# A change to a kernel

A Trainium2 kernel in raw Bass. Each change is traced through the code before it is run; then its result is given, and at the end why.

## The inputs

From the reference program:

~~~python
D_MODEL = 1024
BATCH = 1
SEQ = 256
DEPTH = 2
HEAD_DIM = 64
A_HEADS = 8
A_KV_HEADS = 2
B_GROUPS = ((128, 1), (512, 4), (2048, 16))
B_HEADS_PER_GROUP = 4
B_HEADS = len(B_GROUPS) * B_HEADS_PER_GROUP
GRID_W = 64
ROPE_THETA = 10000.0
Q_BLOCK = 128
N_EXPERTS = 16
N_GROUPS = 4
EXPERTS_PER_GROUP = N_EXPERTS // N_GROUPS
TOP_K = 2
D_EXPERT = 256
LN_EPS = 1e-5
RMS_EPS = 1e-6
DN_ALPHA = (2.0 * DEPTH) ** 0.25
DN_BETA = (8.0 * DEPTH) ** -0.25
A_Q = A_HEADS * HEAD_DIM
A_KV = A_KV_HEADS * HEAD_DIM
B_W = B_HEADS * HEAD_DIM
B_OUT = B_HEADS_PER_GROUP * HEAD_DIM
N_IN = A_Q + 2 * A_KV + 3 * B_W + 2 * D_MODEL
IN_SPLITS = (A_Q, A_Q + A_KV, A_Q + 2 * A_KV, A_Q + 2 * A_KV + B_W,
             A_Q + 2 * A_KV + 2 * B_W, A_Q + 2 * A_KV + 3 * B_W)
CHUNK = 64
N_A_LAYERS = max(1, DEPTH // 2)
N_B_LAYERS = DEPTH - N_A_LAYERS
GLA_HEADS = 4
GLA_DK = D_MODEL // 2 // GLA_HEADS
GLA_DV = D_MODEL // GLA_HEADS
GLA_GATE_RANK = 16
GLA_GATE_TAU = 16.0
DIFF_HEADS = 8
def setup_inputs(seed=0):
    out = dict(first_inputs(seed))
    for name, value in second_inputs(seed + 1).items():
        if name != "x":
            out[name + "_2"] = value
    return out
def setup_inputs(seed=0):
    import zlib
    import numpy as np
    out = dict(_drawn_inputs(seed))
    spreads = {}
    factors = {'b_ada': 3.032,
     'q_norm_g': 8.0,
     'k_norm_g': 8.0,
     'a_b_gate_2': 4.058,
     'a_g_norm_2': 7.878,
     'b_lam_k1_2': 2.88,
     'b_lam_q2_2': 64.0,
     'b_lam_k2_2': 200.0,
     'b_g_sub_2': 22.014,
     'moe_b_group_2': 7.162,
     'moe_b_router_2': 8.0}
    for name, (base, spread) in spreads.items():
        noise = np.random.default_rng([zlib.crc32(name.encode()), seed]).standard_normal(out[name].shape)
        drawn = base * np.exp(spread * noise) if base else spread * noise
        out[name] = jnp.asarray(drawn.astype(out[name].dtype))
    for name, factor in factors.items():
        out[name] = (out[name] * factor).astype(out[name].dtype)
    return out
~~~

## The kernel

This version passes the check below. Parts that the changes do not touch are left out, as marked.

~~~python
import math
from contextlib import ExitStack
import numpy as np
import concourse.bass as bass
from concourse import mybir
F32 = mybir.dt.float32
F32R = mybir.dt.float32r
BF16 = mybir.dt.bfloat16
I32 = mybir.dt.int32
ALU = mybir.AluOpType
ACT = mybir.ActivationFunctionType
AX = mybir.AxisListType.X
# ... lines 13 to 16 left out
KD = D // P
# ... lines 18 to 23 left out
NE = 16
# ... lines 25 to 47 left out
MOE_SLOTS_2 = NE * 3
# ... lines 49 to 62 left out
SLOTS = {}
N_SLOTS = 0
for _name, _n in (
# ... lines 66 to 69 left out
    + [("gla_in", 6), ("gla_out", 2), ("moe2", MOE_SLOTS_2), ("v", 1), ("kvq", 1), ("kvq_rest", 3), ("v_rest", 1), ("diff_out", 2), ("moe3", MOE_SLOTS_2)]
):
    SLOTS[_name] = N_SLOTS
# ... lines 73 to 102 left out
def in_slot(l, b):
    return SLOTS[f"in{l}"] + b + sum(x < b for x in ADA_BEHIND_IN[l])
# ... lines 105 to 113 left out
MOE_NAMES = ("moe0", "moe1", "moe2", "moe3")
def pair_slots(fc):
    return fc + fc // 2
# ... lines 117 to 133 left out
OPEN = {RING: ((SLOTS["moe0"] + 2, SLOTS["in1"]), (SLOTS["moe1"] + 2, N_SLOTS)),
        RING + 1: ((SLOTS["moe0"] + 2, SLOTS["in1"]), (SLOTS["moe1"] + 2, SLOTS["gla_in"]),
                   (SLOTS["moe2"] + 7, SLOTS["v"]), (SLOTS["moe3"] + 7, N_SLOTS)),
        RING + 2: ((SLOTS["gla_in"] + 3, N_SLOTS),),
        RING + 3: ((0, SLOTS["ada0_0"]),),
        RING + 4: ((SLOTS["gla_out"], N_SLOTS),)}
BANKS = RING + len(OPEN)
# ... lines 141 to 154 left out
RING_BANK, RING_ROUND = ring_order()
def first_of_span(s):
    b = RING_BANK[s]
    for first, end in OPEN.get(b, ()):
        if first <= s < end:
            return b not in RING_BANK[first:s]
    return False
def last_in_bank(s):
    return max(q for q in range(s) if RING_BANK[q] == RING_BANK[s])
def nth_round(s):
    return RING_ROUND[s]
def build(nc, x, consts, vecs, cols, rows, ln_vecs, stream, rel_rows, out):
    with ExitStack() as ctx:
# ... lines 168 to 287 left out
        work = [ctx.enter_context(nc.psum_tensor(f"work{i}", [P, W], F32)) for i in range(4)]
# ... lines 289 to 291 left out
        slot_loaded = [sem(f"slot_loaded{i}") for i in range(BANKS)]
# ... lines 293 to 312 left out
        logit_ready, comb_ready = sem("logit_ready"), sem("comb_ready")
# ... lines 314 to 317 left out
        counted, counts_read = sem("counted"), sem("counts_read")
# ... lines 319 to 321 left out
        sel_ready, gathered, xg_by_act, xg_by_dve = (
            sem(n) for n in ("sel_ready", "gathered", "xg_by_act", "xg_by_dve"))
# ... lines 324 to 345 left out
        def slot(s):
            return ring[RING_BANK[s]]
        FREED_BY_JOB = {}
        def slot_free(s):
            if s in FREED_BY_JOB:
                return FREED_BY_JOB[s]
            b = RING_BANK[s]
            return slot_used[b], sum(RING_BANK[q] == b and q not in FREED_BY_JOB for q in range(s + 1))
        @block.gpsimd
        def _(pool):
# ... lines 356 to 363 left out
            pool.wait_ge(slot_loaded[RING_BANK[3]], 16 * nth_round(3))
# ... lines 365 to 370 left out
            pool.wait_ge(slot_loaded[RING_BANK[5]], 16 * nth_round(5))
            pool.dma_start(vec_early, bass.AP(vecs.tensor, 0, [[0, P], [1, N_EARLY_VECS]])).then_inc(tables_loaded, 16)
            pool.dma_start(vec[:, :], bass.AP(vecs.tensor, N_EARLY_VECS, [[0, P], [1, N_VECS - N_EARLY_VECS]]))\
                .then_inc(tables_loaded, 16)
            pool.dma_start(cst[:, N_EARLY:CONST["spare"][0]], consts[:, N_EARLY:CONST["spare"][0]]).then_inc(tables_loaded, 16)
            load_ln(0)
            n_chain, n_done = [0], [0]
            def ada(l, i):
                s = SLOTS[f"ada{i}_{l}"]
                n = ada_before(l) + ada_index(l, i)
                pool.wait_ge(slot_loaded[RING_BANK[s]], 16 * nth_round(s))
                a = ada_acc[:, (n % 2) * W:(n % 2 + 1) * W]
                w = slot(s)[:, :]
                by_k = w.rearrange("p (k n) -> p k n", k=KD)
                pool.tensor_tensor(by_k, by_k, silu_c[:, :, None].to_broadcast([P, KD, W]), ALU.mult).then_inc(pool_chain, 1)
                for half in (SLOT // 2, SLOT // 4):
                    pool.wait_ge(pool_chain, n_chain[0] + 1)
                    n_chain[0] += 1
                    pool.tensor_tensor(w[:, 0:half], w[:, 0:half], w[:, half:2 * half], ALU.add).then_inc(pool_chain, 1)
                n_chain[0] += 1
                pool.wait_ge(pool_chain, n_chain[0])
                pool.wait_ge(ada_used, n - 1)
                layer, piece = ADA_IN_MIXER[l][ada_index(l, i)]
                late = piece in ADA_LATE
                done, count = (pool_chain, n_chain) if late else (ada_by_pool, n_done)
                pool.tensor_tensor(a, w[:, 0:W], w[:, W:2 * W], ALU.add).then_inc(done, 1)
                count[0] += 1
                pool.wait_ge(done, count[0])
                if late:
                    i = ADA_LATE.index(piece)
                    row_at = slice(96 * i, 96 * i + 1)
                    pool.wait_ge(rows_loaded, 16 * 7)
                    pool.tensor_tensor(a[row_at, :], a[row_at, :], early[row_at, layer * W:(layer + 1) * W], ALU.add)\
                        .then_inc(pool_chain, 1)
                    n_chain[0] += 1
                    pool.wait_ge(pool_chain, n_chain[0])
                    pool.tensor_copy(LATE_HI[:, i, :], a).then_inc(pool_chain, 1)
                    n_chain[0] += 1
                    pool.wait_ge(pool_chain, n_chain[0])
                    pool.tensor_tensor(ada_lo[:, (n % 2) * W:(n % 2 + 1) * W], a, LATE_HI[:, i, :], ALU.subtract).then_inc(ada_by_pool, 1)
                    n_done[0] += 1
                    pool.wait_ge(ada_by_pool, n_done[0])
                pool.memset(scrap[:, n:n + 1], 0.0).then_inc(slot_used[RING_BANK[s]], 1)
            def low_part(number):
                pool.wait_ge(x_hi_ready, TT * number + 1)
                pool.tensor_tensor(X_LO[:, 0, :], XN[:, 0, :], X_HI[:, 0, :], ALU.subtract).then_inc(x_lo_ready, 1)
            pool.wait_ge(act_chain, 1)
            for l in range(DEPTH):
                for i in range(ADA_BY_DVE[l], len(ADA_IN_MIXER[l]) - len(ADA_BEHIND_IN[l])):
                    ada(l, i)
                low_part(l)
# ... lines 422 to 432 stand in the diff
            C = Counts()
            J = Jobs()
            acc_groups = [0]
            pe.wait_ge(first_loaded, 16 * N_FIRST)
            pe.wait_ge(consts_set, 2)
            transposed_jobs = []
            def part_transposed(k):
                if transposed_jobs and k % 2 == 0:
                    pe.wait_ge(*transposed_jobs.pop(0))
            def natural(dst, src, w, c0, n, t, last=None, ks=range(KD)):
                for k in ks:
                    part_transposed(k)
                    ins = pe.matmul(dst, src[:, k, t * P:(t + 1) * P], w[:, k, c0:c0 + n],
                                    start=k == 0, stop=k == KD - 1)
                if last is not None:
                    ins.then_inc(last, 1)
            def natural_by_parity(dst, w, c0, n, r, last=None):
                tokens = HT.rearrange("p k (i r) -> p k r i", r=2)
                for k in range(KD):
                    ins = pe.matmul(dst, tokens[:, k, r, :], w[:, k, c0:c0 + n], start=k == 0, stop=k == KD - 1)
                if last is not None:
                    ins.then_inc(last, 1)
            def flipped(dst, src, w, c0, last=None, ks=KD, k0=0, n=P):
                for k in range(ks):
                    part_transposed(k)
                    ins = pe.matmul(dst, w[:, k, c0:c0 + n], src[:, k0 + k, :], start=k == 0, stop=k == ks - 1)
                if last is not None:
                    ins.then_inc(last, 1)
                return ins
            def begin():
                j = J.take()
                if j >= 4:
                    pe.wait_ge(bank_drained[j % 4], nth(j - 4))
                return j, work[j % 4], bank_filled[j % 4]
            def weights(s):
                pe.wait_ge(slot_loaded[RING_BANK[s]], 16 * nth_round(s))
                return slot(s)[:, :].rearrange("p (k n) -> p k n", k=KD)
            def flip_tokens(t, banks=None):
                for half in range(2):
                    pe.wait_ge(xn_ready, C.seen(xn_ready))
                    bank = banks[half] if banks else acc[t + 2 * half]
                    for k in range(4):
                        c = (4 * half + k) * P
                        ins = pe.transpose(bank[:, k * P:(k + 1) * P], XN[:, t, c:c + P], ident)
                    ins.then_inc(xt_flipped, 1)
            def flip_rows(t, half, ready):
                sums, count = ready
                pe.wait_ge(sums, count + 2 * t + half + 1)
# ... lines 481 to 504 left out
            def project_out(name, src, ready, columns, sum_rows=False):
                for t in range(TT):
                    for n in range(2):
                        w = weights(SLOTS[name] + n)
                        if t:
# ... lines 510 to 519 left out
                            release_by_sum(SLOTS[name] + n, 2 * t + n + 1)
# ... lines 521 to 529 left out
                    if k % 4 == 0:
                        pe.wait_ge(raw_taken, C.seen(raw_taken))
                    g = 32 * (k % 4)
                    ins = pe.matmul(work[0][g:g + 32, t * P:(t + 1) * P], ROUTE_W[:, k, :], HT[:, k, t * P:(t + 1) * P],
                                    start=k < 4, stop=k >= 4)
                ins.then_inc(parts_summed, 1)
            def fold_part(n, t):
                pe.wait_ge(parts_by_act, C.seen(parts_by_act))
                pe.matmul(work[1 + t][:, 0:n], PARTS[:, t * P:(t + 1) * P], const("fold")[:, 0:n],
                          start=True, stop=True).then_inc(logits_summed, 1)
            def route_logits(n, ready, between=None):
                flip_rows(1, 1, ready)
                route_part(1)
                fold_part(n, 1)
                if between is not None:
                    between()
            def wait_acc_free():
                if acc_groups[0]:
                    pe.wait_ge(acc_drained, 4 * acc_groups[0])
            def moe(number, fc):
                rest = REST[number]
                s0, per_pair = SLOTS[MOE_NAMES[number]], pair_slots(fc)
                ks = KD // fc
                before_pairs, before_jobs = PAIRS * number, 8 * number
                pe.wait_ge(chosen_ready, C.seen(chosen_ready))
                pe.wait_ge(tables_loaded, 16 * 3)
                pe.wait_ge(consts_set, 3)
                bank = work[2]
                pe.matmul(bank[:, 0:2 * NE], before_h[:, :], chosen_h[:, :], start=True, stop=False)
                pe.matmul(bank[:, NE:2 * NE], ones_h[:, :], CHOSEN[:, 0, :], start=False, stop=True).then_inc(counted, 1)
                pe.matmul(work[1][:, 0:NE], ones_h[:, :], CHOSEN[:, 0, :], start=True, stop=False)
                pe.matmul(work[1][:, 0:NE], ones_h[:, :], CHOSEN[:, 1, :], start=False, stop=True).then_inc(counted, 1)
                if number < DEPTH:
                    pe.wait_ge(late_drained, len(ADA_LATE) * (number + 1))
                def gather(double, kk, bank):
                    pe.wait_ge(sel_ready, 4 * number + double + 1)
                    parts = [(x_part, t) for x_part in (X_HI, X_LO) for t in range(TT)]
                    steps = [(k, n) for k in range(2) for n in range(4)]
                    first = double == 0 and kk == 0
                    if first:
                        steps = [(k, n) for k in range(2) for n in range(3)] + [(k, 3) for k in range(2)]
                    for i, (k, n) in enumerate(steps):
                        if first and i == 6:
                            pe.wait_ge(x_lo_ready, TT * (number + 1))
                        x_part, t = parts[n]
                        c = (2 * kk + k) * P
                        ins = pe.matmul(bank[:, k * 4 * CAP:(k + 1) * 4 * CAP], x_part[:, t, c:c + P],
                                        SEL[:, t, double * 4 * CAP:(double + 1) * 4 * CAP], start=n == 0 and not (first and k), stop=n == 3 and (k == 1 or not first))
# ... lines 578 to 587 stand in the diff
                    pe.wait_ge(xg_by_dve, n)
                def up(p):
                    banks = [work[0], work[3 if p % 2 else 1]]
                    tokens = XG[p // 2 % 2]
                    if 0 < p < PAIRS - 1:
                        wait_gathered(p)
                    if p % 2:
                        pe.wait_ge(back_ready, 4 * number + p // 2 + 1)
# ... lines 596 to 614 stand in the diff
                                    ins = pe.matmul(banks[half][e * CAP:(e + 1) * CAP, :], tokens[:, k, at:at + CAP],
                                                    w[:, kk, e, half * W:(half + 1) * W], start=k == 0, stop=k == KD - 1)
                        ins.then_inc(slot_used[RING_BANK[s]], 1)
                def spread_places(b):
                    for i in range(2):
                        for t in range(TT):
                            at = (2 * b + i) * 2 * CAP
                            ins = pe.transpose(work[3][:, i * T + t * P:i * T + (t + 1) * P],
                                               SEL_F[:, t, at:at + 2 * CAP], ident)
                    ins.then_inc(place_spread, 1)
                def sum_combs(first, last, bank):
                    for p in range(first, last):
                        for t in range(TT):
                            ins = pe.matmul(bank[:, p * 2 * NE:(p + 1) * 2 * NE], SEL[:, t, p * 2 * CAP:(p + 1) * 2 * CAP],
                                            COMB_PARTS[:, t, :], start=t == 0, stop=t == TT - 1)
                    ins.then_inc(comb_summed, 1)
                def flip_act(p):
                    pe.wait_ge(act_ready, before_pairs + p + 1)
                    for f in range(fc):
                        ins = pe.transpose(work[0][:, f * P:(f + 1) * P], ACTS[:, f * P:(f + 1) * P], ident)
                    ins.then_inc(act_flipped, 1)
                def scatter(p, ns=range(2)):
                    for n in ns:
                        pe.wait_ge(y_lo_ready, 2 * (before_pairs + p) + n + 1)
                        for t in range(TT):
                            for part in (Y_HI, Y_LO):
                                ins = pe.matmul(acc[2 * n + t][:, :], BACK[:, p, t * P:(t + 1) * P], part[:, n, :],
                                                start=p == 0 and part is Y_HI, stop=p == PAIRS - 1 and part is Y_LO)
                            if p == PAIRS - 1:
                                ins.then_inc(acc_filled, 1)
                def down(p):
                    banks = [work[3], work[2]] if p % 2 else [work[1], work[2]]
                    if p < PAIRS - 2:
                        wait_gathered(p + 1)
                    if p % 2 == 0:
                        spread_places(p // 2)
                    pe.wait_ge(act_t_ready, before_pairs + p + 1)
                    if p == 1:
                        sum_combs(2, PAIRS, work[1])
                    def part(w, n, f, i):
                        for e in range(2):
                            ins = pe.matmul(banks[n][e * CAP:(e + 1) * CAP, :], ACTT[:, f * P + e * CAP:f * P + (e + 1) * CAP],
                                            w[:, i, e, n * W:(n + 1) * W], start=f == 0, stop=f == fc - 1)
                        return ins
                    for d in range(fc // 2):
                        s = s0 + p * per_pair + fc + d
                        pe.wait_ge(slot_loaded[RING_BANK[s]], 16 * nth_round(s))
                        w = slot(s)[:, :].rearrange("p (f e n) -> p f e n", f=2, e=2)
                        if d < fc // 2 - 1:
# ... lines 664 to 672 left out
                        ins.then_inc(slot_used[RING_BANK[s]], 1)
                def all_tokens():
                    steps = 2 * fc
# ... lines 676 to 696 left out
                    with pe.Fori(0, PAIRS * steps) as i:
                        pe.wait_ge(rest["loaded"], i * (16 * (2 * fc + 1)) + 16 * (2 * fc + 1))
# ... lines 699 to 709 left out
                for p in range(PAIRS):
# ... lines 711 to 713 left out
                    if p < PAIRS - 2:
# ... lines 715 to 720 left out
                        for h in range(2):
                            gather(p // 2 + 1, p % 2 * 2 + h, banks[h])
# ... lines 723 to 788 left out
            s = SLOTS["ada_first"]
# ... lines 790 to 801 left out
            for l in range(DEPTH):
# ... lines 803 to 848 left out
                def gate(i):
                    s = SLOTS[f"gate{i // 2}_{l}"]
# ... lines 851 to 927 left out
                for kk in range(3):
                    j, bank, filled = begin()
                    for k in range(2):
                        for t in range(TT):
                            c = (2 * kk + k) * P
# ... lines 933 to 982 left out
                sa, sbb = SLOTS[f"pa{l}"], SLOTS[f"pb{l}"]
                pe.wait_ge(slot_loaded[RING_BANK[sa]], 16 * nth_round(sa))
                pe.wait_ge(slot_loaded[RING_BANK[sbb]], 16 * nth_round(sbb))
                wa = slot(sa)[:, :].rearrange("p (k n) -> p k n", k=4)
                wb = slot(sbb)[:, 0:2 * D].rearrange("p (k n) -> p k n", k=2)
                for c in range(KD):
                    j, bank, filled = begin()
                    ins = flipped(bank[:, 0:T], OUTT, wa, c * P, ks=4)
                    if c == KD - 1:
                        ins.then_inc(slot_used[RING_BANK[sa]], 1)
# ... lines 993 to 1003 left out
            s = SLOTS["gla_in"]
# ... lines 1005 to 1073 left out
            def flip_gla(t, kk):
                for k in range(2):
                    c = (2 * kk + k) * P
                    ins = pe.transpose(acc[kk][:, k * T + t * P:k * T + (t + 1) * P], XN[:, t, c:c + P], ident)
# ... lines 1078 to 1098 left out
            for kk in range(KD // 2):
                flip_gla(0, kk)
            gate_half(5, 1, 1, job)
            for kk in range(KD // 2):
                if kk % 2 == 0:
                    pe.wait_ge(gla_ready, 2 + kk // 2)
                flip_gla(1, kk).then_inc(gla_flipped, 1)
            transposed_jobs.extend((gla_mt_ready, kk + 1) for kk in range(KD // 2))
# ... lines 1107 to 1113 left out
            def head_pair_half(p, half):
                s = SLOTS["kvq_rest"] + p - 1 if p else SLOTS["kvq"]
                weights(s)
                two_flipped(s, half * T, last_use=half == 1)
            def values_half(b, t):
                s = SLOTS["v_rest" if b else "v"]
# ... lines 1120 to 1151 left out
            def flip_half(i):
                jobs = [begin() for _ in range(2)]
                for t in range(TT):
                    pe.wait_ge(half_ready, 2 * i + t + 1)
                    for kk, (j, bank, filled) in enumerate(jobs):
                        for k in range(2):
                            c = (4 * i + 2 * kk + k) * P
# ... lines 1159 to 1162 left out
            def out_half(n, t, half, ks=None):
                w = weights(SLOTS["diff_out"] + n)
# ... lines 1165 to 1228 left out
            for t in range(TT):
                for n in range(2):
                    if t:
# ... lines 1232 to 1241 left out
                        release_by_sum(SLOTS["diff_out"] + n, 2 * t + n + 1)
# ... lines 1243 to 1248 left out
        def _(sp):
# ... lines 1250 to 1252 left out
            sp.dma_start(slot(0)[:, :], stream[0, :, :]).then_inc(slot_loaded[RING_BANK[0]], 16)
            sp.dma_start(X, x.rearrange("(t p) d -> p t d", p=P)).then_inc(inputs_loaded, 16)
            sp.dma_start(slot(1)[:, :], stream[1, :, :]).then_inc(slot_loaded[RING_BANK[1]], 16)
            sp.dma_start(slot(2)[:, :], stream[2, :, :]).then_inc(slot_loaded[RING_BANK[2]], 16)
            def load_rel_bias():
                sp.wait_ge(rel_stored, 16)
                sp.wait_ge(*slot_free(max(s for s in range(SLOTS["v"]) if RING_BANK[s] == RING + 1)))
# ... lines 1260 to 1264 left out
            for s in range(N_FIRST, N_SLOTS):
                b = RING_BANK[s]
# ... lines 1267 to 1270 left out
                elif first_of_span(s):
                    sp.wait_ge(acc_filled, 4 * (2 * sum(s >= SLOTS[name] for name in MOE_NAMES) - 1))
                if nth_round(s) > 1:
                    sp.wait_ge(*slot_free(last_in_bank(s)))
                sp.dma_start(ring[b][:, :], stream[s, :, :]).then_inc(slot_loaded[b], 16)
                if s == SLOTS["kvq"]:
# ... lines 1277 to 1282 left out
        def _(act):
# ... lines 1284 to 1365 left out
            def moe(number, fc, func, scale, shift):
                rest = REST[number]
                s0, per_pair = SLOTS[MOE_NAMES[number]], pair_slots(fc)
# ... lines 1369 to 1376 left out
                def take_gathered(double, kk, bank, job):
                    act.wait_ge(gathered, 16 * number + job + 1)
                    for k in range(2):
                        kd = 2 * kk + k
                        ins = act.activation(XG[double % 2][:, kd, :], bank[:, k * 4 * CAP:(k + 1) * 4 * CAP], ACT.Identity,
                                             bias=shift[:, kd:kd + 1], scale=scale[:, kd:kd + 1])
                    ins.then_inc(xg_by_act, 1)
                def pair(p):
                    s = s0 + p * per_pair + fc - 1
                    act.wait_ge(*slot_free(s))
                    act.activation(SILU[:, 0:fc * P], work[0][:, 0:fc * P], ACT.Silu).then_inc(silu_ready, 1)
                    if p < PAIRS - 2:
                        bank = work[3] if p == 0 else work[1] if p % 2 else work[2]
                        take_gathered(p // 2 + 1, p % 2 * 2, bank, 4 + 2 * p)
                    act.wait_ge(act_flipped, before_pairs + p + 1)
                    act.activation(ACTT[:, 0:fc * P], work[0][:, 0:fc * P], ACT.Copy).then_inc(act_t_ready, 1)
                    banks = [work[3], work[2]] if p % 2 else [work[1], work[2]]
                    if number < DEPTH:
                        act.wait_ge(y_scaled, 2 * (before_pairs + p) + 1)
                    else:
                        act.wait_ge(half_summed, before_pairs + p + 1)
                    act.activation(Y_HI[:, 0, :], banks[0][:, :], ACT.Copy).then_inc(y_hi_ready, 1)
                    if number < DEPTH:
                        act.wait_ge(y_scaled, 2 * (before_pairs + p) + 2)
                    else:
                        act.wait_ge(*slot_free(s0 + (p + 1) * per_pair - 1))
                    act.activation(Y_HI[:, 1, :], banks[1][:, :], ACT.Copy).then_inc(y_hi_ready, 1)
                def all_tokens():
                    steps, ks = 2 * fc, KD // fc
                    for t in range(TT):
                        act.wait_ge(rest["steps_done"], t + 1)
                        for kd in range(KD):
                            ins = act.activation(HT[:, kd, t * P:(t + 1) * P], work[2 + kd // 4][:, kd % 4 * P:(kd % 4 + 1) * P],
                                                 ACT.Identity, bias=shift[:, kd:kd + 1], scale=scale[:, kd:kd + 1])
                        ins.then_inc(rest["comb_spread"], 1)
                    for b in range(PAIRS):
                        act.wait_ge(rest["steps_done"], TT + b + 1)
                        act.activation(COMB[:, 2 * b:2 * b + 2, :], work[b % 2][:, :].rearrange("p (a b) -> p a b", a=2),
                                       ACT.Copy).then_inc(rest["comb_spread"], 1)
                    with act.Fori(0, PAIRS) as i:
                        for step in range(steps):
                            e, f = step // fc, step % fc
                            act.wait_ge(rest["steps_done"], i * steps + (TT + PAIRS + step))
                            for q in range(fc):
                                w = stream[bass.ds(i * per_pair + (s0 + q), 1), :, :].rearrange("a p (k n) -> p (a k) n", k=ks)
                                for half, dst in enumerate((ALL_GATE, ALL_UP)):
                                    o = (2 * e + half) * fc * P + f * P
                                    act.dma_start(dst[:, q * ks:(q + 1) * ks, :], w[:, :, o:o + P]).then_inc(rest["loaded"], 16)
                            w = stream[bass.ds(i * per_pair + (s0 + fc + f // 2), 1), :, :].rearrange("a p n -> p (a n)")
                            o = f % 2 * 2 * D + e * D
                            act.dma_start(ALL_DOWN, w[:, o:o + D]).then_inc(rest["loaded"], 16)
                            act.wait_ge(rest["summed"], i * steps + (step + 1))
                            act.activation(ALL_SILU, work[0][:, 0:T], ACT.Silu).then_inc(rest["silu"], 1)
                if func is None:
# ... lines 1431 to 1437 stand in the diff
                take_gathered(0, 2, work[2], 2)
                if func is None:
                    table_for(ACT.Silu)
                for p in range(PAIRS):
                    if p == 4:
                        act.wait_ge(overflow_ready, C.seen(overflow_ready))
                        over = act.value_load(overflow[0:1, 0:1], min_val=0, max_val=1)
                    pair(p)
                with act.If(over == 1):
                    all_tokens()
                table_for(ACT.Sqrt)
            def ada_out(l, n, bank, drained, count):
                part, half = n // 2, n % 2
                if part % 3 == 2:
                    act.activation(GAIN[:, part // 3, half * W:half * W + T], bank[:, 0:T], ACT.Copy).then_inc(ada_used, 1)
                    act.activation(GAIN[:, part // 3, half * W + T:(half + 1) * W], bank[:, T:W],
                                   ACT.Copy).then_inc(drained, 1)
                    return
                last_ada[0] = (drained, count)
                o = (2 * (part // 3) + part % 3) * KD + 4 * half
                b, _ = COLS[f"b_ada{l}"]
                for c in range(4):
                    ins = act.activation(mod_col[:, o + c:o + c + 1], bank[:, c:c + 1], ACT.Identity,
                                         bias=col_at(b + 4 * n + c, 1))
                    if c == 0:
                        ins.then_inc(ada_used, 1)
                ins.then_inc(drained, 1)
                if part % 3:
                    act.wait_ge(drained, count)
                    act.activation(mod_col[:, o:o + 4], mod_col[:, o:o + 4], ACT.Identity, bias=const("one")).then_inc(act_chain, 1)
                    C.made(act_chain)
            def ada_after_in(l, b):
                for (layer, n), at in zip(ADA_IN_MIXER[l], ADA_SUMMED_AFTER_IN[l]):
                    if at != b:
                        continue
                    j = J.take()
                    act.wait_ge(bank_filled[j % 4], nth(j))
                    ada_out(layer, n, work[j % 4], bank_drained[j % 4], nth(j))
            fills = [0]
            def fill():
                i = fills[0]
                fills[0] += 1
                act.wait_ge(fill_filled[i % 3], i // 3 + 1)
                return acc[i % 3], fill_drained[i % 3], i // 3 + 1
            def ada_take(s, n):
                bank, drained, _ = fill()
                a = ada_acc[:, (n % 2) * W:(n % 2 + 1) * W]
                act.activation(a[:, 0:T], bank[:, 0:T], ACT.Copy).then_inc(slot_used[RING_BANK[s]], 1)
# ... lines 1486 to 1488 left out
            s = SLOTS["ada_first"]
# ... lines 1490 to 1500 left out
            for l in range(DEPTH):
# ... lines 1502 to 1531 left out
                def gate(i):
                    if l == 0 and i == 0:
                        for s in range(N_SLOTS):
                            if RING_BANK[s] == RING + 3:
# ... lines 1536 to 1540 left out
                    else:
                        s = SLOTS[f"gate{i // 2}_{l}"]
                        act.activation(SIG[:, 2 * i, :], bank[:, 0:T], ACT.Copy).then_inc(slot_used[RING_BANK[s]], 1)
# ... lines 1544 to 1657 left out
            for kk in range(KD // 2):
                act.wait_ge(gla_flipped, kk + 1)
                for k in range(2):
                    kd = 2 * kk + k
                    ins = act.activation(MT[:, kd, :], acc[kk][:, k * T:(k + 1) * T], ACT.Copy, scale=col_at(o + kd, 1))
# ... lines 1663 to 1717 left out
            for kk in range(2):
                copy_out(**pairs(MT[:, 2 * kk:2 * kk + 2, :]), scale=lam[:, 4:5])
# ... lines 1720 to 1726 left out
            for kk in range(2, 4):
                copy_out(**pairs(MT[:, 2 * kk:2 * kk + 2, :]), scale=lam[:, 4:5])
# ... lines 1729 to 1734 left out
        def _(dve):
# ... lines 1736 to 1941 left out
            def combine(scores, divisor):
# ... lines 1943 to 1957 left out
                dve.tensor_tensor(COMB_PARTS[:, :, NE:2 * NE], route_comb, COMB_PARTS[:, :, 0:NE], ALU.subtract).then_inc(comb_ready, 1)
                dve.wait_ge(comb_ready, C.made(comb_ready))
# ... lines 1960 to 1984 left out
                dve.tensor_tensor(el, logits[:, :, 4:20],
                                         vector_(f"b_router{l}")[:, None, :].to_broadcast([P, TT, NE]), ALU.add).then_inc(dve_chain, 1)
                dve.wait_ge(dve_chain, C.made(dve_chain))
                ranks(by_group(rank), by_group(el), TT * 4)
                choose(rank, gl)
            def before_exps():
                dve.tensor_reduce(top_g, gl, AX, ALU.max).then_inc(dve_chain, 1)
                dve.wait_ge(dve_chain, C.made(dve_chain))
                dve.tensor_tensor(ex[:, :, 0:4], gl, top_g[:, :, None].to_broadcast([P, TT, 4]), ALU.subtract).then_inc(dve_chain, 1)
                dve.wait_ge(dve_chain, C.made(dve_chain))
                dve.tensor_reduce(top_e.rearrange("p t g -> p (t g)"), by_group(el), AX, ALU.max).then_inc(dve_chain, 1)
                dve.wait_ge(dve_chain, C.made(dve_chain))
                for t in range(TT):
                    ins = dve.tensor_tensor(ex[:, t, 4:20].rearrange("p (g e) -> p g e", g=4), el[:, t].rearrange("p (g e) -> p g e", g=4),
                                            top_e[:, t, :, None].to_broadcast([P, 4, 4]), ALU.subtract)
                ins.then_inc(logit_ready, 1)
                C.made(logit_ready)
            def combine_second():
                dve.wait_ge(exp_ready, C.seen(exp_ready))
                dve.tensor_reduce(top_g, ex[:, :, 0:4], AX, ALU.add).then_inc(dve_chain, 1)
                dve.wait_ge(dve_chain, C.made(dve_chain))
                combine(ex[:, :, 4:20], top_g)
            def experts(number, fc, scale, shift, before_combine, combine_now, between=()):
                rest = REST[number]
                before_pairs = PAIRS * number
                dve.wait_ge(counted, 2 * number + 1)
                place, chosen = rt(13), CHOSEN
                dve.scalar_tensor_tensor(place, work[2][:, 0:TT * NE].rearrange("p (t n) -> p t n", t=TT), 1.0, chosen,
                                         ALU.add, ALU.mult).then_inc(dve_chain, 1)
                dve.wait_ge(dve_chain, C.made(dve_chain))
                top = route[:, 7 * 32 + 16:7 * 32 + 17]
                def select(d):
                    dve.tensor_tensor(SEL[:, :, d * 4 * CAP:(d + 1) * 4 * CAP].rearrange("p t (e n) -> p t e n", e=4),
                                      place[:, :, 4 * d:4 * d + 4, None].to_broadcast([P, TT, 4, CAP]),
                                      const("place")[:, None, None, :].to_broadcast([P, TT, 4, CAP]),
                                      ALU.is_equal).then_inc(sel_ready, 1)
                def take_gathered(double, kk, bank, job):
                    dve.wait_ge(gathered, 16 * number + job + 1)
                    for k in range(2):
                        kd = 2 * kk + k
                        ins = dve.tensor_scalar(XG[double % 2][:, kd, :], bank[:, k * 4 * CAP:(k + 1) * 4 * CAP],
                                                scale[:, kd:kd + 1], shift[:, kd:kd + 1], ALU.mult, ALU.add)
                    ins.then_inc(xg_by_dve, 1)
                select(0)
                low_part(number)
                dve.wait_ge(counted, 2 * number + 2)
                dve.tensor_reduce(top, work[1][:, 0:NE], AX, ALU.max).then_inc(counts_read, 1)
                dve.wait_ge(counts_read, number + 1)
# ... lines 2033 to 2044 stand in the diff
                    for e in range(2):
                        a = e * CAP
                        src = bank[a:a + CAP, first * 34:last * 34].rearrange("p (a b) -> p a b", b=34)
                        ins = dve.tensor_reduce(comb_slot[a:a + CAP, first:last], src[:, :, e:e + NE + 1:NE], AX, ALU.add)
                    ins.then_inc(comb_slot_ready, 1)
                    dve.wait_ge(comb_slot_ready, 2 * number + half + 1)
                def backs(b):
                    dve.wait_ge(place_spread, 4 * number + b + 1)
                    dve.tensor_copy(BACK[:, 2 * b:2 * b + 2, :], work[3][:, :].rearrange("p (a b) -> p a b", a=2))\
                       .then_inc(back_ready, 1)
                def pair(p):
                    up = work[0][:, F_1:2 * F_1] if fc * P == F_1 else work[3 if p % 2 else 1][:, :]
                    dve.wait_ge(silu_ready, before_pairs + p + 1)
                    dve.scalar_tensor_tensor(ACTS[:, 0:fc * P], SILU[:, 0:fc * P], comb_slot[:, p:p + 1], up,
                                             ALU.mult, ALU.mult).then_inc(act_ready, 1)
                    if p < PAIRS - 2:
                        bank = work[2] if p == 0 or p % 2 else work[3]
                        take_gathered(p // 2 + 1, p % 2 * 2 + 1, bank, 4 + 2 * p + 1)
                    if p % 2 == 0:
                        backs(p // 2)
                    if p == 1:
                        slot_combs(2, PAIRS, work[1])
                    banks = [work[3], work[2]] if p % 2 else [work[1], work[2]]
                    for n in range(2):
                        if number < DEPTH:
                            if n == 0:
                                dve.wait_ge(half_summed, before_pairs + p + 1)
                            else:
                                dve.wait_ge(*slot_free(SLOTS[MOE_NAMES[number]] + (p + 1) * pair_slots(fc) - 1))
                            dve.tensor_tensor(banks[n][:, :], banks[n][:, :], GAIN[:, 1, n * W:(n + 1) * W], ALU.mult)\
                               .then_inc(y_scaled, 1)
                            dve.wait_ge(y_scaled, 2 * (before_pairs + p) + n + 1)
                        dve.wait_ge(y_hi_ready, 2 * (before_pairs + p) + n + 1)
                        dve.tensor_tensor(Y_LO[:, n, :], banks[n][:, :], Y_HI[:, n, :], ALU.subtract).then_inc(y_lo_ready, 1)
                def all_tokens():
                    steps = 2 * fc
                    over_comb = rt(8)
                    for t in range(TT):
                        dve.tensor_tensor(XN[:, t, :], X_HI[:, t, :], X_LO[:, t, :], ALU.add).then_inc(rest["rest_ready"], 1)
                    dve.tensor_scalar(over_comb, place, CAP + 0.5, None, ALU.is_gt).then_inc(rest["product"], 1)
                    dve.wait_ge(rest["product"], 1)
                    dve.tensor_tensor(over_comb, over_comb, route_comb, ALU.mult).then_inc(rest["rest_ready"], 1)
                    dve.wait_ge(rest["comb_spread"], TT + PAIRS)
                    with dve.Fori(0, PAIRS) as i:
                        for step in range(steps):
                            e = step // fc
                            dve.wait_ge(rest["silu"], i * steps + (step + 1))
                            if number < DEPTH:
                                dve.wait_ge(rest["loaded"], i * (steps * 16 * (2 * fc + 1)) + (step + 1) * 16 * (2 * fc + 1))
# ... lines 2094 to 2112 left out
            def ada(s, n, layer=None, split=None):
                dve.wait_ge(slot_loaded[RING_BANK[s]], 16 * nth_round(s))
# ... lines 2115 to 2124 left out
                dve.memset(scrap[:, n:n + 1], 0.0).then_inc(slot_used[RING_BANK[s]], 1)
# ... lines 2126 to 2151 left out
            for l in range(DEPTH):
# ... lines 2153 to 2167 left out
                    dve.tensor_copy(before_h[:, :], const("before"))
# ... lines 2169 to 2239 left out
                for i in range(ADA_BY_DVE[l]):
                    ada(SLOTS[f"ada{i}_{l}"], ada_before(l) + ada_index(l, i))
# ... lines 2242 to 2524 left out
def kernel(**inputs):
# ... lines 2526 to 2533 left out
    def put_pairs(gate, up, down):
        fc = gate.shape[2] // P
        ks = KD // fc
        for e in range(0, NE, 2):
            for q in range(fc):
                put(np.concatenate([m[e + i][k * P:(k + 1) * P] for k in range(q * ks, (q + 1) * ks)
                                    for i in range(2) for m in (gate, up)], 1))
            for d in range(0, fc, 2):
# ... lines 2542 to 2613 left out
~~~

## The check

Each version is built for the chip and then run in the instruction-level simulator with its race detector on. The run must end, and the outputs must be finite and agree with the reference within bounds. A version can fail by a data race, a semaphore race, a deadlock, NaN or inf, wrong values, a read of memory that it has not written, or a refusal by the build. The simulator fills memory that was never written with NaN and refuses most reads of bytes that still belong to an earlier tile.

## Change 1, to the kernel above

~~~diff
--- before.py
+++ after.py
@@ -422,11 +422,15 @@
                 load_ln(2 * l + 1)
                 if l == 0:
                     load_ln(2)
+            def await_slot(s):
+                pool.wait_ge(slot_loaded[RING_BANK[s]], 16 * nth_round(s))
             load_ln(4)
             low_part(2)
+            await_slot(SLOTS["moe2"] + MOE_SLOTS_2 - 1)
             load_ln(5)
             load_ln(6)
             low_part(3)
+            await_slot(SLOTS["moe3"] + MOE_SLOTS_2 - 1)
             load_ln(7)
         @block.tensor
         def _(pe):
@@ -578,10 +582,8 @@
                     ins.then_inc(gathered, 1)
                 pe.wait_ge(x_hi_ready, TT * (number + 1))
                 pe.wait_ge(x_lo_ready, TT * number + 1)
-                for kk in range(KD // 2):
-                    if kk == 1:
-                        pe.wait_ge(counts_read, number + 1)
-                    gather(0, kk, work[kk])
+                for kk in range(2):
+                    gather(0, kk, work[2 + kk])
                 def wait_gathered(p):
                     n = 8 * number + 2 + p
                     pe.wait_ge(xg_by_act, n)
@@ -596,19 +598,22 @@
                     if p == 2:
                         pe.wait_ge(comb_slot_ready, 2 * number + 2)
                     for q in range(fc):
-                        if p == 0 and q == fc - 1:
-                            pe.wait_ge(comb_ready, number + 1)
-                            pe.wait_ge(xg_by_act, 8 * number + 2)
-                            sum_combs(0, 2, work[2])
                         s = s0 + p * per_pair + q
                         pe.wait_ge(slot_loaded[RING_BANK[s]], 16 * nth_round(s))
                         w = slot(s)[:, :].rearrange("p (k e n) -> p k e n", k=ks, e=2)
                         for kk in range(ks):
                             k = q * ks + kk
+                            if p == 0 and k in (2, 4):
+                                pe.wait_ge(xg_by_act if k == 2 else xg_by_dve, 8 * number + 1)
+                                gather(0, k // 2 + 1, work[1 + k // 2])
+                            if p == 0 and k == 6:
+                                pe.wait_ge(comb_ready, number + 1)
+                                pe.wait_ge(xg_by_act, 8 * number + 2)
+                                sum_combs(0, 2, work[2])
                             if p == 0 and k % 2 == 0:
                                 pe.wait_ge(xg_by_dve if k // 2 % 2 else xg_by_act, 8 * number + k // 4 + 1)
                                 if k == 0:
-                                    pe.wait_ge(xg_by_dve, 8 * number + 1)
+                                    pe.wait_ge(counts_read, number + 1)
                             for half in range(2 * fc * P // W):
                                 for e in range(2):
                                     at = (p % 2 * 2 + e) * CAP
@@ -1431,7 +1436,7 @@
                     table_for(ACT.Exp)
                 else:
                     table_for(ACT.Silu)
-                take_gathered(0, 0, work[0], 0)
+                take_gathered(0, 0, work[2], 0)
                 if func is None:
                     act.wait_ge(logit_ready, C.seen(logit_ready))
                     act.activation(route_exp, route_exp, ACT.Exp).then_inc(exp_ready, 1)
@@ -2033,12 +2038,12 @@
                 select(1)
                 select(2)
                 before_combine()
-                take_gathered(0, 1, work[1], 1)
+                take_gathered(0, 1, work[3], 1)
+                combine_now()
                 select(3)
                 dve.tensor_scalar(overflow[:, :], top, CAP + 0.5, None, ALU.is_gt).then_inc(overflow_ready, 1)
                 C.made(overflow_ready)
                 take_gathered(0, 3, work[3], 3)
-                combine_now()
                 def slot_combs(first, last, bank):
                     half = 1 if first else 0
                     dve.wait_ge(comb_summed, 2 * number + half + 1)
~~~

### Trace

1. Hunks in order.
 - Pool: adds `await_slot`, one wait on `slot_loaded` before `load_ln(5)` and one before `load_ln(7)`.
 - PE head of `moe`: only `gather(0, 0, work[2])` and `gather(0, 1, work[3])` remain; the `counts_read` wait leaves this place.
 - PE `up`: for p == 0, gathers 2 and 3 move inside the k loop (k = 2 into `work[2]`, k = 4 into `work[3]`), `sum_combs(0, 2, work[2])` moves to k == 6, and `counts_read` is awaited at k == 0.
 - ACT: job 0 reads `work[2]`.
 - DVE: job 1 reads `work[3]`, and `combine_now()` moves ahead of `select(3)`, the overflow flag and job 3.

2. Constants. KD = 8. `MOE_SLOTS_2` = 48 over 8 pairs gives 6 slots per pair, and `fc + fc // 2` = 6 gives fc = 4, ks = 2 for moe2 and moe3. For D_EXPERT 256, fc = 2, ks = 4. With fc = 4, q = 0..3 covers k pairs (0,1), (2,3), (4,5), (6,7). With fc = 2, q = 0 covers k 0..3 and q = 1 covers k 4..7. The values k = 2, 4, 6 occur once each in both forms.

3. Gather 0 into `work[2]`. That bank holds the place counts, written by PE with `counted`. DVE reads them in the `place` instruction, then waits on `dve_chain`, then runs `select(0)` with `sel_ready`. `gather` waits for `sel_ready >= 4 * number + 1`. The read of the bank is finished by then. Closed by that wait.

4. Gather 1 into `work[3]`, formerly after `counts_read`. Could an earlier reader of `work[3]` be left unordered? `counts_read` is a DVE increment. DVE reads issued before `select(0)` precede `sel_ready`, since that queue is strict FIFO. The DVE instructions between `sel_ready` and `counts_read` are `low_part(number)` and the reduce of `work[1]`, neither of which reads `work[3]`. The removed wait therefore covered no further DVE reader of `work[3]`. ACT readers precede through `x_hi_ready` and, for number < DEPTH, `late_drained`; PE waits for both before the gathers.

5. The counts in `work[1]`. DVE reduces `work[1][:, 0:NE]` and increments `counts_read`. The next writer of `work[1]` is now `up(0)` with half = 1 when fc = 4. At k == 0 the code waits `counts_read, number + 1` before the matmuls. With fc = 2, `range(2 * fc * P // W)` is one trip and `work[1]` is not written. Closed. `work[0]` was last read as route parts by ACT, and `fold_part` waited for `parts_by_act` before the logits existed.

6. Job numbers. PE increments `gathered` once per gather in the order 0, 1, 2, 3. ACT waits 16n+1 for `work[2]`, DVE 16n+2 for `work[3]`, ACT 16n+3 for `work[2]`, DVE 16n+4 for `work[3]`. Source banks now match `work[2 + kk]` and `work[1 + k // 2]`: k = 2 gives `work[2]` with kk = 2, and k = 4 gives `work[3]` with kk = 3. ACT's job 2 line already names `work[2]`, and DVE's job 3 names `work[3]`.

7. Reuse of the banks. k = 2: the wait `xg_by_act >= 8n+1` means ACT has finished job 0, so gather 2 may overwrite `work[2]`. k = 4: `xg_by_dve >= 8n+1` frees `work[3]` for gather 3. k = 6: `xg_by_act >= 8n+2` frees `work[2]` for `sum_combs`. The following wait is `xg_by_dve` at 8n + 6//4 + 1 = 8n+2, so job 3 has left `work[3]` before any later gather to it. All close.

8. Operand readiness in `up(0)`. k = 0: `xg_by_act` 8n+1, XG rows 0,1. k = 2: `xg_by_dve` 8n+1, rows 2,3. k = 4: 4//2 is even, `xg_by_act` 8n+2, rows 4,5. k = 6: `xg_by_dve` 8n+2, rows 6,7. ACT and DVE write rows 4..7 while PE reads lower rows; the columns are disjoint. The dropped `xg_by_dve` wait at k == 0 is met at k == 2.

9. PSUM bits. Could gathers inside an open group damage it? The Trainium skill's PSUM page says that `first_mm` clears one bank on the quadrants written. The open groups are in `work[0]` and `work[1]`; gathers and comb sums go to `work[2]` and `work[3]`. Halves e = 0 and e = 1 occupy separate quadrants. In gather 0 the second column half lacks `start`, but the k = 0 start cleared its bits in `work[2]`, so it overwrites. Closed.

10. Waiting cycle. DVE: `select(0)`, low part, count read, selects 1 and 2, `before_combine`, job 1, `combine_now`, `select(3)`, overflow, job 3. Job 1 needs gather 1, which needs `sel_ready` 1 and the low parts, all issued before. `combine_now` in the second form waits `exp_ready`; ACT produces it after job 0 and `logit_ready`, and `before_exps` increments `logit_ready` before DVE's job 1. ACT's job 0 needs only gather 0. PE at k == 6 waits for `comb_ready`, which no longer waits behind job 3. Job 3 waits for gather 3, issued at k = 4 before the `comb_ready` wait. Gathers 2 and 3 now need weight slots s0 to s0+2 at most; their loads do not visibly depend on those gathers. The four omitted lines in `sp` cannot be checked. No cycle is found.

11. Effect of moving `combine_now` on data. `select(3)` reads `place` = `rt(13)` afterwards. `all_tokens` already reads `place` after the old `combine_now`, beside `route_comb`, so `place` outlives it. The overflow instruction reads `top` = `route[:, 240:241]` afterwards; before, it read it ahead of the combine. Does `combine` write column 240? Its body and the definitions of `top_g` and `rt` are left out, so this stays open. If it were overwritten by a fraction, the flag would read zero and only a run with an expert over 64 tokens per column would be wrong. No printed line shows such a write.

12. `select(3)` later: PE uses double 3 only at `gather(p // 2 + 1, ...)` with p = 4 and waits `sel_ready` 4n+4. `sum_combs(2, PAIRS, ...)` in `down(1)` reads all SEL columns; DVE's job 3 follows `select(3)` on the same queue, and `up(0)` waited for `xg_by_dve` 8n+2. ACT reads `overflow` at p == 4 after its own wait. Closed.

13. Pool waits. `await_slot(SLOTS["moe2"] + 47)` follows `low_part(2)`, so PE's `x_lo_ready` need is already served. The last moe2 slot loads as PE releases earlier slots, which needs no norm parameters of the layer after. By its index `load_ln(5)` serves the norm after moe2, `load_ln(6)` the norm after the diff mixer; both come after this point. `low_part(3)` precedes the moe3 wait, and `load_ln(7)` serves the last norm. The body of `load_ln` is left out. The bank's later loads need `slot_free`, so a higher count still implies this slot's full 16; no two loads of one bank overlap.

14. Weighing. Banks, counts and waits agree. The riskiest new access is gather 2 into `work[2]` in the middle of `up(0)`, closed by `pe.wait_ge(xg_by_act if k == 2 else xg_by_dve, 8 * number + 1)`. The remaining doubt is `top` surviving `combine`. The forecast is a pass.

Verdict before the run: it passes the check (chance of passing: 83 in 100).

### Result

The version passed the check. It also gave the right result on a Trainium2 chip.

## Why change 1 passed

A near version deadlocked:

~~~text
DeadlockException: Deadlock detected!
simulate(): machine quiescent with 25 timeline(s) still parked — deadlock:
  core 0 I-1109: parked on SemWait { wait: SyncWait { sync_type: semaphore, id: 168, ant_name: Some("comb_ready"), wait_mode: sem_ge_imm, wait_value: Some(1), wait_reg: None }, receive_overhead_ns: 12 }
  core 0 I-139: parked on SemWait { wait: SyncWait { sync_type: semaphore, id: 136, ant_name: Some("ln_used"), wait_mode: sem_ge_imm, wait_value: Some(2), wait_reg: None }, receive_overhead_ns: 8 }
[cut]
~~~

From that version to this one:

~~~diff
--- before.py
+++ after.py
@@ -599,8 +599,4 @@
                         pe.wait_ge(comb_slot_ready, 2 * number + 2)
                     for q in range(fc):
-                        if p == 0 and q == fc - 1:
-                            pe.wait_ge(comb_ready, number + 1)
-                            pe.wait_ge(xg_by_act, 8 * number + 2)
-                            sum_combs(0, 2, work[2])
                         s = s0 + p * per_pair + q
                         pe.wait_ge(slot_loaded[RING_BANK[s]], 16 * nth_round(s))
@@ -611,4 +607,8 @@
                                 pe.wait_ge(xg_by_act if k == 2 else xg_by_dve, 8 * number + 1)
                                 gather(0, k // 2 + 1, work[1 + k // 2])
+                            if p == 0 and k == 6:
+                                pe.wait_ge(comb_ready, number + 1)
+                                pe.wait_ge(xg_by_act, 8 * number + 2)
+                                sum_combs(0, 2, work[2])
                             if p == 0 and k % 2 == 0:
                                 pe.wait_ge(xg_by_dve if k // 2 % 2 else xg_by_act, 8 * number + k // 4 + 1)
@@ -2040,9 +2040,9 @@
                 before_combine()
                 take_gathered(0, 1, work[3], 1)
+                combine_now()
                 select(3)
                 dve.tensor_scalar(overflow[:, :], top, CAP + 0.5, None, ALU.is_gt).then_inc(overflow_ready, 1)
                 C.made(overflow_ready)
                 take_gathered(0, 3, work[3], 3)
-                combine_now()
                 def slot_combs(first, last, bank):
                     half = 1 if first else 0
~~~

The easiest place to break was the order of gather 3 and the `comb_ready` wait inside `up(0)`. The near version kept that wait under `if p == 0 and q == fc - 1:`, ahead of the k loop. With fc = 2, `ks = KD // fc` is 4, so q = 1 starts at k = 4, the trip that issues gather 3. PE would wait for `comb_ready` first. DVE would raise it only in `combine_now()`, then placed after `take_gathered(0, 3, work[3], 3)`, which needs gather 3.

The message shows an instruction parked on `comb_ready` with `wait_value: Some(1)`. That fits `number + 1` with number 0. That this is PE, and that DVE is the other side, is likely, since no engine is named. The `ln_used` wait is likely only a follower.

This version has `if p == 0 and k == 6:`, so gather 3 (k = 4) is always issued before the wait, for both fc values. It also calls `combine_now()` before job 3, so `comb_ready` no longer depends on gather 3. By the printed code either move alone breaks the cycle; neither alone was run. With fc = 4, q = 3 starts at k = 6, so the old placement would not close this cycle there. The rule comes from the code: a queue that waits must already have issued whatever its signaller needs.

The trace in hindsight. The forecast was right. Step 10 decided it: gather 3 is issued at k = 4 before the `comb_ready` wait, and `comb_ready` no longer sits behind job 3. Step 2 supplied the k ranges for fc = 2 and 4.

Step 12 is false in two places. "only at `gather(p // 2 + 1, ...)` with p = 4": p // 2 + 1 is 3 for p = 4 and p = 5, and `sum_combs(2, PAIRS, ...)` reads those columns too. "reads all SEL columns": it reads from 4 * CAP to 16 * CAP.

Step 10 assumed that `before_combine` is `before_exps`; step 13 guessed from indices what `load_ln` serves. The pass shows no failure from either on this input. Step 11's doubt about `top` is settled only for this input.

To carry over. When a gather is moved into a loop whose trips depend on fc, work out for every fc whether each wait in that loop comes after the gather its signaller needs, and check where the signalling engine places its own wait for that gather.
